# A change to a kernel

A Trainium2 kernel in raw Bass. Each change is traced through the code before it is run; then its result is given, and at the end why.

## The inputs

From the reference program:

~~~python
D_MODEL = 1024
BATCH = 1
SEQ = 512
DEPTH = 2
DEC_BATCH = 8
DEC_SEQ = 8
PAST_LEN = 512
PAGE_SIZE = 128
N_A_LAYERS = DEPTH // 2
N_B_LAYERS = DEPTH - N_A_LAYERS
HGRN_EXPAND = 128
HGRN_HEADS = D_MODEL // HGRN_EXPAND
HGRN_DK = HGRN_EXPAND
HGRN_DV = D_MODEL // HGRN_HEADS
HGRN_FD = HGRN_HEADS * HGRN_DK
HGRN_CHUNK = 64
FOX_HEAD_DIM = 64
FOX_HEADS = D_MODEL // FOX_HEAD_DIM
FOX_SCALE = FOX_HEAD_DIM ** -0.5
Q_BLOCK = 128
D_FF = ((8 * D_MODEL // 3 + 127) // 128) * 128
CONV_W = 3
EPS = 1e-6
kernel_name = "yoco_hgrn2_fox_convffn_step"
~~~

The reference program's inputs, by name, type and shape:

~~~text
x_prompt: float32 [1, 512, 1024]
x_sample: float32 [8, 8, 1024]
cache_k: float32 [40, 128, 16, 64]
cache_v: float32 [40, 128, 16, 64]
cache_logf: float32 [40, 128, 16]
state_hgrn: float32 [1, 8, 8, 128, 128]
state_conv: float32 [2, 8, 2, 2816]
page_table: int32 [8, 4]
norm_mix: float32 [2, 1024]
norm_ffn: float32 [2, 1024]
hgrn_w_in: float32 [1, 1024, 4096]
hgrn_lb_param: float32 [1, 1024]
hgrn_onorm: float32 [1, 128]
hgrn_w_o: float32 [1, 1024, 1024]
kv_norm: float32 [1024]
w_kvf: float32 [1024, 2064]
fox_b_f: float32 [16]
k_norm: float32 [64]
fox_w_qg: float32 [1, 1024, 2048]
q_norm: float32 [1, 64]
fox_w_o: float32 [1, 1024, 1024]
ffn_w_in: float32 [2, 1024, 5632]
ffn_conv_w: float32 [2, 3, 2816]
ffn_conv_b: float32 [2, 2816]
ffn_w_out: float32 [2, 2816, 1024]
~~~

## The kernel

This version passes the check below. Parts that the changes do not touch are left out, as marked.

~~~python
from contextlib import ExitStack
import concourse.bass as bass
from concourse import mybir
F32 = mybir.dt.float32
F32R = mybir.dt.float32r
BF16 = mybir.dt.bfloat16
U8 = mybir.dt.uint8
I32 = mybir.dt.int32
ALU = mybir.AluOpType
ACT = mybir.ActivationFunctionType
AX = mybir.AxisListType
P = 128
SEQ = 512
NSEQ = 8
DSEQ = 8
NS = NSEQ * DSEQ
T = SEQ + NS
HALF = T // 2
DT = 8
# ... lines 20 to 22 left out
CH = 128
NCH = SEQ // CH
PAGES = 4
EPS = 1e-6
LEVELS = [64, 32, 16, 8, 4, 2, 1]
SAMPLE_GRAM = {3: 0, 5: 5, 6: 6, 7: 7}
# ... lines 29 to 31 left out
B_MIX, B_WO0, B_FI0, B_FO0, B_KV, B_QG, B_WO1, B_FI1, B_FO1 = 0, 32, 40, 84, 108, 125, 141, 149, 193
# ... lines 33 to 52 left out
def build(nc, d):
    ctx = ExitStack()
    with ctx:
        def sb(name, shape, dt=F32):
            return ctx.enter_context(nc.sbuf_tensor(name, shape, dt))
        def sem(name):
            return ctx.enter_context(nc.semaphore(name))
# ... lines 60 to 86 left out
        mx = Region("mix")
        oh = mx("oh", [P, DT, T], F32R)
        ol = mx("ol", [P, DT, T], F32R)
        keep = mx("keep", [P, T])
        mean_head = mx("mean_head", [P, P])
        masks = mx("masks", [P, 8, P], U8, 1)
        blk = mx("blk", [P, 8])
        fr = mx("fr", [P, T]); fl = mx("fl", [P, T])
        qr = mx("qr", [P, T]); ql = mx("ql", [P, T])
        gr = mx("gr", [P, T]); gl = mx("gl", [P, T]); gate = mx("gate", [P, T])
        kd0 = fr
        b_ = mx("b", [P, 2, T]); k_ = mx("k", [P, 2, T]); q_ = mx("q", [P, 2, T])
        vT = mx("vT", [P, T])
# ... lines 100 to 107 stand in the diff
        osq = og
        ff = Region("ffn")
        gh = ff("gh", [P, FT, T], F32R)
        glo = ff("glo", [P, FT, T], F32R)
        UW = 2 + SEQ + NSEQ * (2 + DSEQ)
# ... lines 113 to 119 left out
        KT = kv("KT", [P, DT, T])
        Vt = kv("Vt", [P, NCH, 8 * P])
# ... lines 122 to 128 left out
        pg = kv("pg", [1, NSEQ * PAGES], I32)
        gate_log = kv("gate_log", [P, T])
        C = ssq
        t1 = Region("kvt", q_at)
        CL = t1("CL", [P, SEQ]); keep_c = t1("keep_c", [P, T])
# ... lines 134 to 140 left out
        Kd = t3("Kd", [P, DT, T])
        Vd = t3("Vd", [P, PAGES, 8 * P])
        neg_rep = t3("neg_rep", [P, P])
        bfc = t3("bfc", [P, 2 * P + NSEQ * NS], BF16, 2)
        assert t3.at <= x_at + 2 * DT * T * 4
        t4 = Region("att")
        QX = t4("QX", [P, 2, 2, SEQ])
        cX = t4("cX", [4, 2, SEQ], F32R)
        sel = t4("sel", [4, 2, P], F32R)
        Pr = t4("Pr", [P, 2, SEQ]); wide_at = t4.at; PT = t4("PT", [P, 2, NCH, P]); OT = t4("OT", [P, NCH, P])
        Qb = t4("Qb", [P, 8 * 144]); Pd = t4("Pd", [P, T]); PTd = t4("PTd", [P, PAGES + 1, P])
# ... lines 152 to 158 left out
        acc = ctx.enter_context(nc.psum_tensor("acc", [P, 2, 2, 512], F32))
        aux = ctx.enter_context(nc.psum_tensor("aux", [P, 4, 512], F32))
# ... lines 161 to 164 left out
        hi_done, lo_done, block_done, evac = sem("hi_done"), sem("lo_done"), sem("block_done"), sem("evac")
# ... lines 166 to 175 left out
        vT_ps, v_ok, vb_ok, kT_ps, kT_ok = [sem(n) for n in ("vT_ps", "v_ok", "vb_ok", "kT_ps", "kT_ok")]
# ... lines 177 to 184 left out
        ld_kv, pg_in, cl_in, fx_ok, fb_ok, fe_t, flf_ok, c16_ok, f_out, c_scan, rep_ps, c_ok, c_dram = [sem(n) for n in (
            "ld_kv", "pg_in", "cl_in", "fx_ok", "fb_ok", "fe_t", "flf_ok", "c16_ok", "f_out", "c_scan", "rep_ps", "c_ok", "c_dram")]
        gq_ok, kr_ok, ksq_ok, km_ps, kln_ok, krk_ok, kn_ok, v2_ok, v2_ps, vt_ok, z_set = [sem(n) for n in (
# ... lines 188 to 191 left out
        qx_ok, sc_ps, mx_ok, ex_ok, rc_ok, t_ps, pt_ok, pv_ps, ov_ok, u_ps, go_ok, ch_ok, cl_ok = [sem(n) for n in (
            "qx_ok", "sc_ps", "mx_ok", "ex_ok", "rc_ok", "t_ps", "pt_ok", "pv_ps", "ov_ok", "u_ps", "go_ok", "ch_ok", "cl_ok")]
        kd_in, vd_in, kn_in, qb_ok, cc_ok, d_ps, dmx_ok, dex_ok, drc_ok, dpn_ok, dt_ps, dpt_ok, dpv_ps, dgo_ok, zero_ok = [
            sem(n) for n in ("kd_in", "vd_in", "kn_in", "qb_ok", "cc_ok", "d_ps", "dmx_ok", "dex_ok", "drc_ok", "dpn_ok",
# ... lines 196 to 203 left out
        class Pos:
            def __init__(self, b0, i=0, step=0):
                assert step % RAW == 0
                self.b, self.slot, self.lap = b0 + step * i, b0 % RAW, b0 // RAW + (step // RAW) * i
        @block.sync
        def _(sp):
# ... lines 210 to 225 left out
            sp.dma_start(Z[:].rearrange("p a n -> p (a n)")[:, 0:8 * P], d["masks"]).then_inc(ld_mask, 16)
# ... lines 227 to 245 left out
            sp.wait_ge(block_done, B_KV)
# ... lines 247 to 256 left out
            for n in range(NSEQ):
                for j in range(PAGES):
                    sp.dma_start(CL[FOX * n:FOX * n + FOX, P * j:P * j + P], row_of(d["cache_f"], page(n, j)))\
                        .then_inc(cl_in, 16)
# ... lines 261 to 278 left out
            sp.wait_ge(block_done, B_QG)
# ... lines 280 to 285 left out
            sp.wait_ge(block_done, B_WO1)
# ... lines 287 to 293 left out
        def _(act):
            def hi(pos, width=1024):
                wait(act, block_done, pos.b - SPL + 1)
                act.wait_ge(w_in[pos.slot], 16 * pos.lap + 16)
                nc.scalar.activation(w_hi[:, pos.slot % SPL, 0:width], w_raw[:, pos.slot, 0:width], ACT.Copy)\
                    .then_inc(hi_done, 1)
# ... lines 300 to 306 left out
            def gain_hi(dst, m, g):
                nc.scalar.activation(tile_of(dst, m), tile_of(h, m), ACT.Copy, scale=col_of(gains, g + m)).then_inc(x_hi, 1)
            def stats(n):
                act.wait_ge(norm_ps, n + 1)
                nc.scalar.activation(halves(sq[:]), aux[:, 0:2, 0:HALF], ACT.Ln, bias=eps[:, 0:1]).then_inc(ln_done, 1)
# ... lines 312 to 326 left out
            def mixer(t, par, front, rec, tail):
                hd, td = t - 1, t - 2
                if front:
                    hi(Pos(1, t, 4))
# ... lines 331 to 339 left out
                if tail:
                    act.wait_ge(o_ps, td + 1)
                    nc.scalar.activation(osq[:, 0:SEQ], aux[:, 0, :], ACT.Square).then_inc(osq_ok, 1)
                    nc.scalar.activation(osq[:, SEQ:T], aux[:, 1, 0:NS], ACT.Square).then_inc(osq_ok, 1)
# ... lines 344 to 347 left out
                if tail:
                    act.wait_ge(on_ps, td + 1)
                    nc.scalar.activation(orr[:, 0:SEQ], aux[:, 3, :], ACT.Ln, bias=eps[:, 0:1]).then_inc(oln_ok, 1)
                    nc.scalar.activation(orr[:, SEQ:T], aux[:, 1, 64:64 + NS], ACT.Ln, bias=eps[:, 0:1]).then_inc(oln_ok, 1)
                    act.wait_ge(oln_ok, 2 * td + 2)
                    nc.scalar.activation(orr[:], orr[:], ACT.Exp, scale=-0.5).then_inc(orr_ok, 1)
                if front:
                    hi(Pos(2, t, 4))
                    softlog(fr, fl, fr_ok, f_t, t, b_ok, kd0_ok)
                if tail:
                    act.wait_ge(ogg_ok, td + 1)
                    nc.scalar.activation(tile_of(oh, td), og[:], ACT.Copy).then_inc(oh_ok, 1)
# ... lines 360 to 364 left out
                if rec:
                    act.wait_ge(vT_ps, hd + 1)
                    nc.scalar.activation(V[:], aux[:, 3, :].rearrange("p (c s) -> p c s", c=NCH), ACT.Copy).then_inc(v_ok, 1)
                    nc.scalar.activation(Vs[:], aux[0:NS, 2, 0:P], ACT.Copy).then_inc(v_ok, 1)
                if front:
                    hi(Pos(3, t, 4))
                if rec:
# ... lines 372 to 378 stand in the diff
                    rec_exp(hd, 4)
                if front:
                    hi(Pos(4, t, 4))
# ... lines 382 to 394 left out
            for m in range(DT):
                act.wait_ge(ld_h[m], 16)
                gain_hi(xh, m, G_MIX)
                if m == 0:
                    hi(Pos(0))
                square(m, m)
            hi(Pos(1))
            stats(0)
            def stage0():
                hi(Pos(2))
                softlog(fr, fl, fr_ok, f_t, 0)
                hi(Pos(3))
# ... lines 407 to 409 left out
                hi(Pos(4))
# ... lines 411 to 419 left out
            def ffn(layer, b_in, b_out, g_next, n_norm, h_base, s_base):
                n_h0 = h_base
                for m in range(DT):
                    hi(Pos(b_in - 8 + m + 1))
                    out_tile(m, n_h0 + m + 1, None, s_base + m, G_FFN + 8 * layer)
# ... lines 425 to 435 stand in the diff
                                     (a_[:, SEQ:T].rearrange("p (n t) -> p n t", n=NSEQ),
                                      u[:, 2 + SEQ:UW].rearrange("p (n t) -> p n t", n=NSEQ)[:, :, 2:])):
                        nc.scalar.activation(dst, src, ACT.Identity, scale=col_of(gains, cw + 2 * FT + f),
                                             bias=col_of(gains, G_CB + FT * layer + f)).then_inc(c0_ok, 1)
# ... lines 440 to 457 stand in the diff
                        act.wait_ge(h_ok, n_h0 + 8 + m + 1)
                        if g_next is not None:
                            if isinstance(i, int) and m == 0:
# ... lines 461 to 468 left out
            def key_norm(src, p, n):
# ... lines 470 to 472 left out
                nc.scalar.activation(halves(sq[:]), aux[:, 0:2, 0:HALF], ACT.Ln, bias=eps[:, 0:1]).then_inc(kln_ok, 1)
                wait(act, kn_ok, n)
                act.wait_ge(kln_ok, n + 1)
                nc.scalar.activation(sq[:], sq[:], ACT.Exp, scale=-0.5).then_inc(krk_ok, 1)
            def value_out(p, n):
                act.wait_ge(v2_ps, n + 1)
                nc.scalar.activation(Vt[:, :, bass.ds(P * p, P)], aux[:, 3, :].rearrange("p (c s) -> p c s", c=NCH), ACT.Copy)\
                    .then_inc(vt_ok, 1)
                nc.scalar.activation(Vst[0:NS, bass.ds(P * p, P)], aux[0:NS, 2, 0:P], ACT.Copy).then_inc(vt_ok, 1)
            hi(Pos(B_KV + 1))
# ... lines 483 to 489 left out
            def kv_pair(k, p, i, step, first):
                hi(Pos(B_KV + 2 + 2 * k, i, step))
                if not first:
                    value_out(p - 1, p - 1)
                gain_hi(x2h, p, G_MIX + DT)
                hi(Pos(B_KV + 3 + 2 * k, i, step))
                key_norm(KT, p, p)
# ... lines 497 to 523 left out
            def att(i, cur, prev):
                def ex(x):
# ... lines 526 to 528 left out
                    if not (isinstance(i, int) and n < 2):
                        act.wait_ge(t_ps, n - 1)
                    if not (isinstance(i, int) and n < 8):
# ... lines 532 to 534 left out
                def tcopy(x):
# ... lines 536 to 538 left out
                    if not (isinstance(i, int) and n < 2):
                        act.wait_ge(pv_ps, n - 1)
                    nc.scalar.activation(PT[:, x % 2, 0:tb + 1, :],
                                         T_ps[:, 0:P * (tb + 1)].rearrange("p (c s) -> p c s", c=tb + 1), ACT.Copy)\
                        .then_inc(pt_ok, 1)
                if prev:
                    act.wait_ge(dmx_ok, i)
                    if not (isinstance(i, int) and i < 2):
# ... lines 547 to 555 left out
                if prev:
                    act.wait_ge(dt_ps, i)
                    if not (isinstance(i, int) and i < 2):
                        act.wait_ge(dpv_ps, 2 * i - 2)
                    nc.scalar.activation(PTd[:, 0:PAGES, :], D_ps[:, 0, :].rearrange("p (c s) -> p c s", c=PAGES), ACT.Copy)\
                        .then_inc(dpt_ok, 1)
                    nc.scalar.activation(PTd[0:NS, PAGES, :], D_ps[0:NS, 1, 0:P], ACT.Copy).then_inc(dpt_ok, 1)
                if cur:
                    for x in range(2, 8):
                        tcopy(x - 2)
                        ex(x)
                    tcopy(6)
            att(0, True, False)
            act.wait_ge(zero_ok, 6)
            att(1, True, True)
            with act.Fori(1, 4) as i:
                att(2 * i, True, True)
                att(2 * i + 1, True, True)
            att(8, False, True)
            act.wait_ge(go_ok, 8)
            act.wait_ge(dgo_ok, 16)
            for p in range(DT):
                nc.scalar.activation(ah[:, p, :], GT[:, p, :], ACT.Copy).then_inc(ah_ok, 1)
            ffn(1, B_FI1, B_FO1, None, 3, 16, 24)
        @block.vector
        def _(dve):
            def lo(pos, width=1024):
                dve.wait_ge(hi_done, pos.b + 1)
                nc.vector.tensor_tensor(w_lo[:, pos.slot % SPL, 0:width], w_raw[:, pos.slot, 0:width],
                                        w_hi[:, pos.slot % SPL, 0:width].bitcast(F32), ALU.subtract).then_inc(lo_done, 1)
            def gain_lo(dst, src_hi, m, g, n):
                dve.wait_ge(x_hi, n + 1)
                nc.vector.scalar_tensor_tensor(out=tile_of(dst, m), in0=tile_of(h, m), scalar=col_of(gains, g + m),
                                               in1=tile_of(src_hi, m).bitcast(F32), op0=ALU.mult, op1=ALU.subtract)\
                    .then_inc(x_lo, 1)
            def scaled(dst, b, tp, done):
                dve.wait_ge(block_done, b + 1)
                nc.vector.tensor_tensor(halves(dst), acc[:, tp, :, 0:HALF], halves(rms[:]), ALU.mult).then_inc(done, 1)
# ... lines 594 to 597 left out
            def diff(hd, rp, j):
# ... lines 599 to 603 left out
                nc.vector.tensor_tensor(ev[:, :, 1, :], bv[:, :, 1, :], mid.to_broadcast([P, n, m]), ALU.subtract)
                nc.vector.tensor_tensor(ev[:, :, 0, :], mid.to_broadcast([P, n, m]), bv[:, :, 0, :], ALU.subtract)\
                    .then_inc(diff_ok, 1)
            def zed(hd, rp, j):
# ... lines 608 to 611 left out
                nc.vector.tensor_tensor(zv[:, :, 1, :], qv[:, :, 1, :], ev[:, :, 1, :], ALU.mult)
                nc.vector.tensor_tensor(zv[:, :, 0, :], kv[:, :, 0, :], ev[:, :, 0, :], ALU.mult).then_inc(z_ok, 1)
            def take(hd, g):
                wait(dve, gram_used, 8 * hd + g)
                dve.wait_ge(gram_ps, 8 * hd + g + 1)
# ... lines 617 to 623 stand in the diff
                hd, rp, td = t - 1, 1 - par, t - 2
                b0 = 4 * t
                def new_state(c):
                    dve.wait_ge(s1_ps, 2 * td + c + 1)
                    dve.wait_ge(s0_mul, td + 1)
                    s1 = S1[:, 4 * c:4 * c + 4]
                    nc.vector.tensor_tensor(s1, s1, aux[:, 2, :].rearrange("p (n v) -> p n v", n=4), ALU.add)\
                        .then_inc(s1_ok, 1)
                if front:
                    lo(Pos(1, t, 4))
                if rec:
# ... lines 635 to 638 left out
                    pb = b_[:, rp, 0:SEQ].rearrange("p (c s) -> p c s", c=NCH)
                    sbv = b_[:, rp, SEQ:T].rearrange("p (c s) -> p c s", c=NSEQ)
                    wait(dve, kT_ps, hd)
                    nc.vector.tensor_tensor(kd[:, 0:SEQ].rearrange("p (c s) -> p c s", c=NCH),
                                            pb[:, :, CH - 1:CH].to_broadcast([P, NCH, CH]), pb, ALU.subtract)
                    nc.vector.tensor_tensor(kd[:, SEQ:T].rearrange("p (c s) -> p c s", c=NSEQ),
                                            sbv[:, :, DSEQ - 1:DSEQ].to_broadcast([P, NSEQ, DSEQ]), sbv, ALU.subtract)\
# ... lines 646 to 650 left out
                    nc.vector.tensor_tensor(kd[:], kd[:], k_[:, rp], ALU.mult).then_inc(kd_ok, 1)
# ... lines 652 to 655 left out
                if rec:
                    dve.wait_ge(eb_ok, hd + 1)
                    wait(dve, o_ps, hd)
                    nc.vector.tensor_tensor(qd[:], q_[:, rp], eb[:], ALU.mult).then_inc(qd_ok, 1)
                    zed(hd, rp, 1)
                    diff(hd, rp, 2)
                if tail:
                    dve.wait_ge(orr_ok, td + 1)
                    g = gains[:, G_ON:G_ON + 1]
                    nc.vector.scalar_tensor_tensor(out=og[:, 0:SEQ], in0=aux[:, 0, :], scalar=g, in1=orr[:, 0:SEQ],
                                                   op0=ALU.mult, op1=ALU.mult).then_inc(og_ok, 1)
                    nc.vector.scalar_tensor_tensor(out=og[:, SEQ:T], in0=aux[:, 1, 0:NS], scalar=g, in1=orr[:, SEQ:T],
                                                   op0=ALU.mult, op1=ALU.mult).then_inc(og_ok, 1)
                    dve.wait_ge(og_ok, 2 * td + 2)
                    dve.wait_ge(gate_ok, td + 1)
                    nc.vector.tensor_tensor(og[:], og[:], gate[:], ALU.mult).then_inc(ogg_ok, 1)
# ... lines 672 to 684 left out
                if front:
                    logsig(fr, fl, f_t, lf_ok, t)
                    dve.wait_ge(lf_ok, t + 1)
                    nc.vector.tensor_tensor_scan(b_[:, par, :], keep[:], fl[:], 0.0, ALU.mult, ALU.add).then_inc(b_ok, 1)
# ... lines 689 to 699 left out
                if front:
                    lo(Pos(3, t, 4))
# ... lines 702 to 719 left out
                if front:
                    lo(Pos(4, t, 4))
                if rec:
# ... lines 723 to 727 left out
                    dv = aux[:, 3, :].rearrange("p (c v) -> p c v", c=NCH)
                    nc.vector.tensor_copy(S[:, 0], dv[:, 0]).then_inc(s_step, 1)
                    for c in range(1, NCH):
                        dve.wait_ge(s_step, 4 * hd + c)
                        nc.vector.scalar_tensor_tensor(out=S[:, c], in0=S[:, c - 1],
                                                       scalar=eb[:, CH * c + CH - 1:CH * c + CH],
                                                       in1=dv[:, c], op0=ALU.mult, op1=ALU.add).then_inc(s_step, 1)
                    take(hd, 7)
# ... lines 736 to 741 stand in the diff
                if m == 0:
                    lo(Pos(0))
            dve.wait_ge(rms_done, 1)
            dve.wait_ge(ld_const, 80)
            dve.wait_ge(ld_mask, 16)
            nc.vector.tensor_copy(masks[:].rearrange("p a n -> p (a n)"), Z[:].rearrange("p a n -> p (a n)")[:, 0:8 * P])\
# ... lines 748 to 756 left out
            def add_h(m, b, tp, n_h):
                dve.wait_ge(block_done, b + 1)
                nc.vector.tensor_tensor(halves(tile_of(h, m)), halves(tile_of(h, m)), acc[:, tp, :, 0:HALF], ALU.add)\
# ... lines 760 to 762 left out
            def ffn(layer, b_in, b_out, g_next, n_norm, h_base, x_base, t_in, t_out):
                for m in range(DT):
                    lo(Pos(b_in - 8 + m + 1))
                    add_h(m, b_in - 8 + m, (t_in - 8 + m) % 2, h_base + m + 1)
                    gain_lo(xl, xh, m, G_FFN + 8 * layer, x_base + m)
                lo(Pos(b_in + 1))
                dve.wait_ge(rms_done, n_norm + 1)
# ... lines 770 to 781 stand in the diff
                    wait(dve, c2_ok, 2 * n)
                    nc.vector.tensor_tensor(u[:, 2:2 + HALF], acc[:, tp, 0, 0:HALF], rms[:, 0:HALF], ALU.mult)
                    nc.vector.tensor_tensor(u[:, 2 + HALF:2 + SEQ], acc[:, tp, 1, 0:SEQ - HALF], rms[:, HALF:SEQ], ALU.mult)
                    us = u[:, 2 + SEQ:UW].rearrange("p (n t) -> p n t", n=NSEQ)
                    nc.vector.tensor_tensor(us[:, :, 2:], acc[:, tp, 1, SEQ - HALF:HALF].rearrange("p (n t) -> p n t", n=NSEQ),
                                            rms[:, SEQ:T].rearrange("p (n t) -> p n t", n=NSEQ), ALU.mult).then_inc(u_ok, 1)
                    dve.wait_ge(u_ok, n + 1)
                    nc.vector.sem_inc(evac, 1)
                    lo(Pos(b_in + 2 * k + 2, i, 4))
                    cw = G_CW + 3 * FT * layer
                    dve.wait_ge(c0_ok, 2 * n + 2)
                    dve.wait_ge(ubuf_ok, n + 1)
                    at = a_[:, SEQ:T].rearrange("p (n t) -> p n t", n=NSEQ)
                    for j in (1, 0):
                        w = col_of(gains, cw + FT * j + f)
                        nc.vector.scalar_tensor_tensor(out=a_[:, 0:SEQ], in0=u[:, j:j + SEQ], scalar=w, in1=a_[:, 0:SEQ],
                                                       op0=ALU.mult, op1=ALU.add)
                        nc.vector.scalar_tensor_tensor(out=at, in0=us[:, :, j:j + DSEQ], scalar=w, in1=at,
# ... lines 800 to 805 stand in the diff
                    dve.wait_ge(prod_ok, n + 1)
# ... lines 807 to 821 stand in the diff
                        add_h(m, b_out + 3 * m + 2, (t_out + m4) % 2, h_base + 8 + m + 1)
                        if g_next is not None:
                            gain_lo(xl, xh, m, g_next, x_base + 8 + m)
# ... lines 825 to 831 left out
            def key_gain(dst, p, n, g):
                dve.wait_ge(krk_ok, n + 1)
                nc.vector.scalar_tensor_tensor(out=tile_of(dst, p), in0=tile_of(dst, p), scalar=g, in1=sq[:],
                                               op0=ALU.mult, op1=ALU.mult).then_inc(kn_ok, 1)
            lo(Pos(B_KV + 1))
            dve.wait_ge(rms_done, 3)
            dve.wait_ge(block_done, B_KV + 1)
            dve.wait_ge(ld_kv, 64)
            nc.vector.tensor_scalar(gq[:], gains[:, G_Q:G_Q + 1], 0.125, None, ALU.mult).then_inc(gq_ok, 1)
            nc.vector.memset(Vst[:], 0.0).then_inc(z_set, 1)
            nc.vector.tensor_tensor(halves(fx[:]), acc[0:FOX, T_KV % 2, :, 0:HALF], halves(rms[0:FOX, :]), ALU.mult).then_inc(fx_ok, 1)
            dve.wait_ge(fx_ok, 1)
            nc.vector.sem_inc(evac, 1)
            nc.vector.tensor_scalar(fx[:], fx[:], gains[0:FOX, G_BF:G_BF + 1], None, ALU.add).then_inc(fb_ok, 1)
            lo(Pos(B_KV + 2))
# ... lines 847 to 849 left out
            dve.wait_ge(flf_ok, 1)
            nc.vector.tensor_tensor_scan(c16[:], keep_c[0:FOX, :], fx[:], 0.0, ALU.mult, ALU.add).then_inc(c16_ok, 1)
            dve.wait_ge(c16_ok, 1)
# ... lines 853 to 863 stand in the diff
                    lo(Pos(B_KV + 2 + 2 * k, i, step))
                key_raw(KT, p, p, b, (T_KV + 1) % 2)
                gain_lo(x2l, x2h, p, G_MIX + DT, 24 + p)
                lo(Pos(B_KV + 3 + 2 * k, i, step))
                if not (isinstance(p, int) and p < 2):
                    dve.wait_ge(v_out[k], 16 * (i if k == 0 else i))
                scaled(vT2[:, k, :], b + 1, T_KV % 2, v2_ok)
                dve.wait_ge(v2_ok, p + 1)
# ... lines 872 to 877 stand in the diff
                kv_pair(1, 2 * i + 1, i, 4, False)
            dve.wait_ge(gq_ok, 1)
            def qg_pair(k, p, i, step):
                b = B_QG + 2 * p
                lo(Pos(B_QG + 1 + 2 * k, i, step))
                if isinstance(p, int) and p == 0:
# ... lines 884 to 888 left out
                    dve.wait_ge(c_ok, 1)
                key_raw(QT, p, p + 8, b, T_QG % 2)
                lo(Pos(B_QG + 2 + 2 * k, i, step))
# ... lines 892 to 904 left out
            def att(i, cur, prev):
                def mx(x):
                    n = 8 * i + x
                    w = P * (x % 4 + 1)
                    dve.wait_ge(sc_ps, n + 1)
                    nc.vector.tensor_reduce(nm[:, x:x + 1], S_ps(x % 2)[:, 0:w], AX.X, ALU.max, negate=True).then_inc(mx_ok, 1)
                def over(x):
# ... lines 912 to 919 left out
                    nc.vector.tensor_scalar(OT[:, tb, 64 * a:64 * a + 64], O_ps[:, 64 * a:64 * a + 64],
                                            rr[:, x % 8:x % 8 + 1], None, ALU.mult).then_inc(ov_ok, 1)
                def diagonal(hf):
                    dve.wait_ge(dpv_ps, 2 * i - 1 + hf)
                    for a in range(2):
                        r, o = slice(64 * a, 64 * a + 64), 64 * hf + 8 * a
                        g = GT[r, 4 * hf:4 * hf + 4, bass.ds(SEQ + DSEQ * (i - 1), DSEQ)]
                        nc.vector.tensor_tensor(g[:, 0:3, :], O2_ps[r, 0:3 * 144].rearrange("p (k c) -> p k c", c=144)[:, :, o:o + 8],
                                                g[:, 0:3, :], ALU.mult)
                        last = nc.vector.tensor_tensor(g[:, 3, :], O2_ps[r, 3 * 144 + o:3 * 144 + o + 8], g[:, 3, :], ALU.mult)
                    last.then_inc(dgo_ok, 1)
# ... lines 931 to 933 left out
                if cur:
                    mx(0)
                if prev:
# ... lines 937 to 940 left out
                    nc.vector.tensor_scalar(Pd[:], Pd[:], dm[:, 2:3], None, ALU.mult).then_inc(dpn_ok, 1)
                if cur:
                    mx(1)
                if prev:
                    over(-1)
                if cur:
                    nc.vector.tensor_scalar(cc[:], C[:], col_of(seq_col, i), None, ALU.mult).then_inc(cc_ok, 1)
                    mx(2)
                if prev:
                    dve.wait_ge(u_ps, i)
                    g = tile_of(GT, i - 1)[:, 0:SEQ]
                    nc.vector.tensor_tensor(g, U_ps, g, ALU.mult).then_inc(go_ok, 1)
# ... lines 953 to 956 left out
                if cur:
                    mx(3)
                    over(1)
                    mx(4)
                    over(2)
                if prev:
                    diagonal(1)
                if cur:
                    for x in range(5, 8):
# ... lines 966 to 977 stand in the diff
            with dve.Fori(1, 4) as i:
                att(2 * i, True, True)
                att(2 * i + 1, True, True)
# ... lines 981 to 986 left out
        def _(pool):
            def add_square(n):
                pool.wait_ge(sq_done, n + 1)
                nc.gpsimd.tensor_tensor(ssq[:], ssq[:], sq[:], ALU.add).then_inc(ssq_done, 1)
# ... lines 991 to 998 left out
            def mixer(t, par, front, rec, tail):
# ... lines 1000 to 1005 left out
                if rec:
                    pool.wait_ge(g_sig, hd + 1)
                    wait(pool, ogg_ok, hd)
                    nc.gpsimd.tensor_tensor(gate[:], gr[:], gl[:], ALU.mult).then_inc(gate_ok, 1)
# ... lines 1010 to 1012 left out
                if tail:
                    pool.wait_ge(s_step, 4 * td + 4)
                    pool.dma_start(row_of(d["hgrn_p"], td), S[:, NCH - 1]).then_inc(s_out, 16)
# ... lines 1016 to 1018 left out
                if rec:
# ... lines 1020 to 1022 left out
                    e = eb[:, SEQ:T].rearrange("p (n t) -> p n t", n=NSEQ)[:, :, DSEQ - 1:DSEQ]
                    nc.gpsimd.tensor_tensor(S1[:], S0[:], e.to_broadcast([P, NSEQ, P]), ALU.mult).then_inc(s0_mul, 1)
                if front:
                    pool.wait_ge(q_sig, t + 1)
                    nc.gpsimd.tensor_tensor(q_[:, par], qr[:], ql[:], ALU.mult).then_inc(q_ok, 1)
# ... lines 1028 to 1034 stand in the diff
            mixer(0, 0, True, False, False)
            mixer(1, 1, True, True, False)
            with pool.Fori(1, 4) as i:
                mixer(2 * i, 0, True, True, True)
# ... lines 1039 to 1048 left out
            def ffn(layer, b_in, has_next, s_base):
# ... lines 1050 to 1056 left out
                def pair(f):
                    n = FT * layer + f
                    us = u[:, 2 + SEQ:UW].rearrange("p (n t) -> p n t", n=NSEQ)
                    ci = cin[:, bass.ds(16 * f, 16)].rearrange("p (n t) -> p n t", n=NSEQ)
                    wait(pool, c2_ok, 2 * n)
                    nc.gpsimd.tensor_copy(us[:, :, 0:2], ci).then_inc(ubuf_ok, 1)
                    pool.wait_ge(u_ok, n + 1)
                    nc.gpsimd.tensor_copy(cst[:, bass.ds(18 * f, 2)], u[:, SEQ:SEQ + 2]).then_inc(cst_ok, 1)
                    nc.gpsimd.tensor_copy(cst[:, bass.ds(18 * f + 2, 16)].rearrange("p (n t) -> p n t", n=NSEQ),
                                          us[:, :, DSEQ:DSEQ + 2]).then_inc(cst_ok, 1)
                    pool.wait_ge(sil_ok, n + 1)
                    nc.gpsimd.tensor_tensor(sil[:], sil[:], rms[:], ALU.mult).then_inc(silr_ok, 1)
                pair(0)
                with pool.Fori(1, FT) as f:
                    pair(f)
# ... lines 1072 to 1081 left out
            def kv_pair(k, p):
                pool.wait_ge(v2_ok, p + 1)
                pool.dma_start(row_of(d["v_out"], p), vT2[:, k, :]).then_inc(v_out[k], 16)
                pool.wait_ge(kn_ok, p + 1)
                pool.dma_start(row_of(d["k_out"], p), tile_of(KT, p)).then_inc(k_out[k], 16)
# ... lines 1087 to 1098 stand in the diff
                    nc.gpsimd.tensor_copy(QX[r, k, a, :], QT[r, bass.ds(i, 1), 0:SEQ].rearrange("p a n -> p (a n)"))\
                        .then_inc(qx_ok, 1)
            def sample_queries(i):
                wait(pool, d_ps, i)
                for a in range(2):
                    r = slice(64 * a, 64 * a + 64)
                    wait(pool, qx_ok, 2 * i + 2)
                    wait(pool, qb_ok, 2 * i + a)
# ... lines 1107 to 1115 stand in the diff
            pool.wait_ge(zero_ok, 5)
            nc.gpsimd.memset(PTd[:], 0.0).then_inc(zero_ok, 1)
            pool.wait_ge(zero_ok, 6)
            queries(1, 1)
            sample_queries(1)
            with pool.Fori(1, 4) as i:
                for k in range(2):
                    queries(k, 2 * i + k)
                    sample_queries(2 * i + k)
            ffn(1, B_FI1, False, 24)
# ... lines 1126 to 1135 left out
        def _(pe):
            def gemm(pos, tile, tp, kts, rh, rl, first=True, last=True, wait_x=None, mid=None):
                pe.wait_ge(lo_done, pos.b + 1)
                if first:
                    wait(pe, evac, tile - 1)
                sp_ = pos.slot % SPL
                for j, kt in enumerate(kts):
                    if wait_x is not None:
                        pe.wait_ge(wait_x[0], wait_x[1] + kt + 1)
                    for n, (W, X) in enumerate(((w_hi, rl), (w_lo, rh), (w_hi, rh))):
                        for hf in range(2):
                            mm = nc.tensor.matmul(acc[:, tp, hf, 0:HALF], W[:, sp_, 128 * j:128 * j + 128],
                                                  X[:, kt, HALF * hf:HALF * hf + HALF],
                                                  start=(first and j == 0 and n == 0),
                                                  stop=(last and j == len(kts) - 1 and n == 2))
                    if mid is not None and j in mid:
                        mid[j]()
                mm.then_inc(block_done, 1)
            def norm(n, n_ssq):
                pe.wait_ge(ssq_done, n_ssq)
                for hf in range(2):
                    mm = nc.tensor.matmul(aux[:, hf, 0:HALF], mean_all[:], ssq[:, HALF * hf:HALF * hf + HALF],
                                          start=True, stop=True)
                mm.then_inc(norm_ps, 1)
            def gram(hd, rp, g):
                if g == 0:
                    pe.wait_ge(k_ok, hd + 1)
                    pe.wait_ge(q_ok, hd + 1)
                    lhs, rhs = k_[:, rp], q_[:, rp]
                else:
                    pe.wait_ge(z_ok, 7 * hd + g)
                    lhs = rhs = Z[:, (g - 1) % 2]
                wait(pe, gram_used, 8 * hd + g - 1)
                for c in range(NCH):
                    mm = nc.tensor.matmul(aux[:, g % 2, CH * c:CH * c + CH], lhs[:, CH * c:CH * c + CH],
                                          rhs[:, CH * c:CH * c + CH], start=True, stop=True)
                if g in SAMPLE_GRAM:
                    if g == 3:
                        pe.wait_ge(kT_ok, 2 * hd + 2)
# ... lines 1175 to 1181 stand in the diff
                    nc.tensor.transpose(aux[:, 3, CH * c:CH * c + CH], src[:, CH * c:CH * c + CH], ident[:])
                return nc.tensor.transpose(aux[0:NS, 2, 0:P], src[:, SEQ:T], ident[:])
            def mixer(t, par, front, rec, tail):
                hd, rp, td = t - 1, 1 - par, t - 2
# ... lines 1186 to 1197 left out
                def ds():
                    pe.wait_ge(kT_ok, 2 * hd + 2)
                    for c in range(NCH):
                        mm = nc.tensor.matmul(aux[:, 3, CH * c:CH * c + CH], kT[:, c], V[:, c], start=True, stop=True)
                    mm.then_inc(ds_ps, 1)
                def outs():
# ... lines 1204 to 1207 left out
                    for c in range(NCH):
                        o = aux[:, 0, CH * c:CH * c + CH]
                        nc.tensor.matmul(o, V[:, c], A[:, c], start=True, stop=(c == 0))
                        if c:
                            nc.tensor.matmul(o, S[:, c - 1], qd[:, CH * c:CH * c + CH], start=False, stop=True)
                    o = aux[:, 1, 0:NS]
                    for n in range(NSEQ):
                        nc.tensor.matmul(o[:, DSEQ * n:DSEQ * n + DSEQ], S0[:, n], qd[:, SEQ + DSEQ * n:SEQ + DSEQ * (n + 1)],
                                         start=(n == 0), stop=False)
                    nc.tensor.matmul(o, Vs[:], As[:], start=False, stop=True).then_inc(o_ps, 1)
                def state(c):
                    pe.wait_ge(vb_ok, td + 1)
                    wait(pe, s1_ok, 2 * td + c) if c else None
                    nc.tensor.matmul(aux[:, 2, :], kTs[:], Vb[:, 4 * c:4 * c + 4, :], start=True, stop=True).then_inc(s1_ps, 1)
                def onorm():
                    pe.wait_ge(s_step, 4 * td + 4)
                    pe.wait_ge(osq_ok, 2 * td + 2)
                    nc.tensor.matmul(aux[:, 3, :], mean_head[:], osq[:, 0:SEQ], start=True, stop=True)
                    nc.tensor.matmul(aux[:, 1, 64:64 + NS], mean_head[:], osq[:, SEQ:T], start=True, stop=True).then_inc(on_ps, 1)
# ... lines 1227 to 1257 left out
            def ffn(layer, b_in, b_out, t_in, t_out, x_base, n_norm, n_ssq, rh, rl, wait_first):
# ... lines 1259 to 1261 left out
                gemm(Pos(b_in), t_in, t_in % 2, range(DT), xh, xl, wait_x=(x_lo, x_base))
# ... lines 1263 to 1269 left out
                with pe.Fori(0, 2) as i:
                    for m in range(4):
                        for c, kts in enumerate(FO_K):
                            if m == 0:
                                pe.wait_ge(glo_ok, FT * layer + kts[-1] + 1)
                            gemm(Pos(b_out + 3 * m + c, i, 12), t_out + 4 * i + m, (t_out + m) % 2, kts, gh, glo,
                                 first=(c == 0), last=(c == 2))
# ... lines 1277 to 1279 left out
            def key_mean(n):
                pe.wait_ge(ksq_ok, n + 1)
                for hf in range(2):
                    mm = nc.tensor.matmul(aux[:, hf, 0:HALF], pair_mean[:], sq[:, HALF * hf:HALF * hf + HALF], start=True, stop=True)
                mm.then_inc(km_ps, 1)
# ... lines 1285 to 1288 left out
            def kv_pair(k, p, i, step):
                gemm(Pos(B_KV + 1 + 2 * k, i, step), T_KV + 1 + 2 * p, (T_KV + 1) % 2, range(DT), xh, xl)
                if isinstance(p, int) and p == 0:
# ... lines 1292 to 1294 left out
                    nc.tensor.matmul(aux[:, 2, 0:NS], rep16[:], c16[:, SEQ:T], start=True, stop=True).then_inc(rep_ps, 1)
                else:
                    if isinstance(p, int) and p == 1:
                        pe.wait_ge(c_ok, 1)
# ... lines 1299 to 1306 left out
            def qg_pair(k, p, i, step):
                first = isinstance(p, int) and p == 0
                gemm(Pos(B_QG + 2 * k, i, step), T_QG + 2 * p, T_QG % 2, range(DT), x2h, x2l, wait_x=(x_lo, 24) if first else None)
# ... lines 1310 to 1319 left out
            def att(k, i, cur, prev):
# ... lines 1321 to 1329 left out
                def turn_p(x):
# ... lines 1331 to 1333 left out
                    for j in range(tb + 1):
                        mm = nc.tensor.transpose(T_ps[:, P * j:P * j + P], Pr[:, x % 2, P * j:P * j + P], ident[:])
                    mm.then_inc(t_ps, 1)
                def pv(x):
# ... lines 1338 to 1340 left out
                    for j in range(tb + 1):
                        at = P * i if x >= 0 else P * (i - 1)
                        mm = nc.tensor.matmul(O_ps[:, 0:P], PT[:, x % 2, j, :], Vt[:, j, bass.ds(at, P)],
                                              start=(j == 0), stop=(j == tb))
                    mm.then_inc(pv_ps, 1)
                def sample_scores(piece):
# ... lines 1347 to 1355 left out
                    else:
# ... lines 1357 to 1360 left out
                        nc.tensor.matmul(D_ps[:, 1, HALF - NS:HALF], idb,
                                         bfc[:, bass.ds(2 * P + NS * i, NS)], start=False, stop=True).then_inc(d_ps, 1)
                def sample_out(p):
# ... lines 1364 to 1371 left out
                    mm = nc.tensor.matmul(o, Vst[:, P * p:P * p + P], PTd[:, PAGES, :], start=False, stop=True)
                    if p % 4 == 3:
                        mm.then_inc(dpv_ps, 1)
                if cur:
                    pe.wait_ge(qx_ok, 2 * i + 2)
                    pe.wait_ge(cx_in[k], 16 * (i // 2 + 1) if isinstance(i, int) else 8 * i + 16 - 8 * k)
# ... lines 1378 to 1383 left out
                if prev:
                    pe.wait_ge(dpn_ok, i)
                    for j in range(PAGES):
                        nc.tensor.transpose(D_ps[:, 0, P * j:P * j + P], Pd[:, P * j:P * j + P], ident[:])
                    nc.tensor.transpose(D_ps[0:NS, 1, 0:P], Pd[:, SEQ:T], ident[:]).then_inc(dt_ps, 1)
# ... lines 1389 to 1391 left out
                if prev:
# ... lines 1393 to 1395 left out
                    if not (isinstance(i, int) and i < 2):
                        pe.wait_ge(go_ok, i - 1)
                    for j in range(NCH):
                        mm = nc.tensor.transpose(U_ps[:, P * j:P * j + P], OT[:, j, :], ident[:])
                    mm.then_inc(u_ps, 1)
# ... lines 1401 to 1422 left out
                if cur:
                    for x in range(5, 8):
                        sample_scores(x - 4)
                        score(x)
                        turn_p(x - 1)
                        pv(x - 2)
                    sample_scores(4)
            pe.wait_ge(zero_ok, 4)
            pe.wait_ge(ld_mask, 48)
            pe.wait_ge(kn_in, 1)
            pe.wait_ge(vt_ok, 16)
            pe.wait_ge(gt_ok, 8)
            att(0, 0, True, False)
            att(1, 1, True, True)
            with pe.Fori(1, 4) as i:
                att(0, 2 * i, True, True)
# ... lines 1439 to 1441 left out
def consts():
# ... lines 1443 to 1452 left out
    c[0:NS, C_BLK:C_BLK + 8] = (i[:NS, None] // 8 == i[None, :8])
# ... lines 1454 to 1462 left out
def kernel(**inputs):
# ... lines 1464 to 1473 left out
    x = np.concatenate([v["x_prompt"].reshape(SEQ, -1), v["x_sample"].reshape(NS, -1)]).T.reshape(DT, P, T)
# ... lines 1475 to 1487 left out
    cc, masks = consts()
# ... lines 1489 to 1544 left out
~~~

## The check

Each version is built for the chip and then run in the instruction-level simulator with its race detector on. The run must end, and the outputs must be finite and agree with the reference within bounds. A version can fail by a data race, a semaphore race, a deadlock, NaN or inf, wrong values, a read of memory that it has not written, or a refusal by the build. The simulator fills memory that was never written with NaN and refuses most reads of bytes that still belong to an earlier tile.

## Change 1, to the kernel above

~~~diff
--- before.py
+++ after.py
@@ -100,8 +100,8 @@
         eb = mx("eb", [P, T]); qd = mx("qd", [P, T]); kd = mx("kd", [P, T])
         E = mx("E", [P, 2, T]); Z = mx("Z", [P, 2, T])
         A = mx("A", [P, NCH, P]); As = mx("As", [NS, NS])
-        V = mx("V", [P, NCH, P]); Vs = mx("Vs", [NS, P]); Vb = mx("Vb", [NS, NSEQ, P])
-        kT = mx("kT", [P, NCH, P]); kTs = mx("kTs", [NS, P])
+        V = mx("V", [P, NCH, P]); Vs = mx("Vs", [NS, P]); Vb = mx("Vb", [P, NSEQ, P])
+        kT = mx("kT", [P, NCH, P]); kTs = mx("kTs", [P, P])
         S = mx("S", [P, NCH, P])
         S0 = mx("S0", [P, NSEQ, P]); S1 = mx("S1", [P, NSEQ, P])
         orr = mx("orr", [P, T]); og = mx("og", [P, T])
@@ -372,7 +372,7 @@
                     rec_exp(hd, 3)
                     act.wait_ge(kT_ps, hd + 1)
                     nc.scalar.activation(kT[:], aux[:, 3, :].rearrange("p (c s) -> p c s", c=NCH), ACT.Copy).then_inc(kT_ok, 1)
-                    nc.scalar.activation(kTs[:], aux[0:NS, 2, 0:P], ACT.Copy).then_inc(kT_ok, 1)
+                    nc.scalar.activation(kTs[0:NS, :], aux[0:NS, 2, 0:P], ACT.Copy).then_inc(kT_ok, 1)
                 if front:
                     softlog(qr, ql, qr_ok, q_t, t, q_ok)
                 if rec:
@@ -425,11 +425,9 @@
                 hi(Pos(b_in + 1))
                 stats(n_norm)
                 nc.scalar.preload_act_table_set("silu_and_others")
-                def pair(k, i, first):
+                def pair(k, i):
                     f = 2 * i + k
                     n = FT * layer + f
-                    if not first:
-                        hi(Pos(b_in + 2 * k + 1, i, 4))
                     act.wait_ge(u_ok, n + 1)
                     cw = G_CW + 3 * FT * layer
                     for dst, src in ((a_[:, 0:SEQ], u[:, 2:2 + SEQ]),
@@ -440,18 +438,19 @@
                     hi(Pos(b_in + 2 * k + 2, i, 4))
                     act.wait_ge(c2_ok, 2 * n + 2)
                     nc.scalar.activation(sil[:], a_[:], ACT.Silu).then_inc(sil_ok, 1)
+                    hi(Pos(b_in + 2 * k + 3, i, 4))
                     act.wait_ge(prod_ok, n + 1)
                     nc.scalar.activation(tile_of(gh, f), sil[:], ACT.Copy).then_inc(gh_ok, 1)
-                pair(0, 0, True)
-                pair(1, 0, False)
+                pair(0, 0)
+                pair(1, 0)
                 with act.Fori(1, FT // 2) as i:
-                    pair(0, i, False)
-                    pair(1, i, False)
+                    pair(0, i)
+                    pair(1, i)
                 nc.scalar.preload_act_table_set("natural_log_exp_and_others")
                 def body(i, last):
                     for m4 in range(4):
                         for c in range(3):
-                            if not (last and m4 == 3 and c == 2):
+                            if not (last and m4 == 3 and c == 2) and not (isinstance(i, int) and i == m4 == c == 0):
                                 nxt = (c + 1) % 3
                                 hi(Pos(b_out + 3 * m4 + c + 1, i, 12), 128 * len(FO_K[nxt]) if not (m4 == 3 and c == 2) else 1024)
                         m = 4 * i + m4
@@ -617,7 +616,7 @@
                 nc.vector.sem_inc(taking, 1)
                 mk = masks[:, g:g + 1, :]
                 if g in SAMPLE_GRAM:
-                    nc.vector.copy_predicated(As[:], masks[0:NS, SAMPLE_GRAM[g], 0:NS], aux[0:NS, 2, 0:NS])
+                    nc.vector.copy_predicated(As[:], masks[0:NS, SAMPLE_GRAM[g], 0:NS], aux[0:NS, 2, P - NS:P])
                 nc.vector.copy_predicated(A[:], mk.to_broadcast([P, NCH, P]),
                                           aux[:, g % 2, :].rearrange("p (c s) -> p c s", c=NCH)).then_inc(gram_used, 1)
             def mixer(t, par, front, rec, tail):
@@ -736,6 +735,8 @@
             nc.vector.memset(eps[:], EPS).then_inc(setup, 1)
             nc.vector.memset(A[:], 0.0)
             nc.vector.memset(As[:], 0.0)
+            nc.vector.memset(kTs[NS:P, :], 0.0)
+            nc.vector.memset(Vb[NS:P], 0.0)
             dve.wait_ge(ld_gain, 16)
             for m in range(DT):
                 gain_lo(xl, xh, m, G_MIX, m)
@@ -770,12 +771,10 @@
                 dve.wait_ge(s_out, 16 * HEADS)
                 dve.wait_ge(s1_out, 16 * HEADS)
                 nc.vector.memset(u[:, 0:2], 0.0)
-                def pair(k, i, first):
+                def pair(k, i):
                     f = 2 * i + k
                     n = FT * layer + f
                     b = b_in + 2 * f
-                    if not first:
-                        lo(Pos(b_in + 2 * k + 1, i, 4))
                     tp = (t_in) % 2
                     dve.wait_ge(block_done, b + 1)
                     wait(dve, cst_ok, 2 * n)
@@ -800,6 +799,7 @@
                                                        op0=ALU.mult, op1=ALU.add).then_inc(c2_ok, 1)
                         if j == 1:
                             dve.wait_ge(c2_ok, 2 * n + 1)
+                    lo(Pos(b_in + 2 * k + 3, i, 4))
                     dve.wait_ge(silr_ok, n + 1)
                     dve.wait_ge(block_done, b + 2)
                     nc.vector.tensor_tensor(halves(sil[:]), acc[:, 1 - tp, :, 0:HALF], halves(sil[:]), ALU.mult).then_inc(prod_ok, 1)
@@ -807,15 +807,15 @@
                     nc.vector.sem_inc(evac, 1)
                     dve.wait_ge(gh_ok, n + 1)
                     nc.vector.tensor_tensor(tile_of(glo, f), sil[:], tile_of(gh, f).bitcast(F32), ALU.subtract).then_inc(glo_ok, 1)
-                pair(0, 0, True)
-                pair(1, 0, False)
+                pair(0, 0)
+                pair(1, 0)
                 with dve.Fori(1, FT // 2) as i:
-                    pair(0, i, False)
-                    pair(1, i, False)
+                    pair(0, i)
+                    pair(1, i)
                 def body(i, last):
                     for m4 in range(4):
                         for c in range(3):
-                            if not (last and m4 == 3 and c == 2):
+                            if not (last and m4 == 3 and c == 2) and not (isinstance(i, int) and i == m4 == c == 0):
                                 nxt = (c + 1) % 3
                                 lo(Pos(b_out + 3 * m4 + c + 1, i, 12), 128 * len(FO_K[nxt]) if not (m4 == 3 and c == 2) else 1024)
                         m = 4 * i + m4
@@ -853,11 +853,6 @@
             nc.vector.tensor_copy(c16h[:], c16[:]).then_inc(ch_ok, 1)
             dve.wait_ge(ch_ok, 1)
             nc.vector.tensor_tensor(c16l[:], c16[:], c16h[:].bitcast(F32), ALU.subtract).then_inc(cl_ok, 1)
-            dve.wait_ge(cl_in, 16 * NSEQ * PAGES)
-            nc.vector.tensor_tensor_scan(C[:, 0:SEQ], keep_c[:, 0:SEQ], CL[:], 0.0, ALU.mult, ALU.add).then_inc(c_scan, 1)
-            dve.wait_ge(c_scan, 1)
-            dve.wait_ge(rep_ps, 1)
-            nc.vector.tensor_scalar(C[:, SEQ:T], aux[:, 2, 0:NS], C[:, SEQ - 1:SEQ], None, ALU.add).then_inc(c_ok, 1)
             def kv_pair(k, p, i, step, first):
                 b = B_KV + 1 + 2 * p
                 if not first:
@@ -872,6 +867,11 @@
                 nc.vector.sem_inc(evac, 1)
                 key_gain(KT, p, p, gains[:, G_K:G_K + 1])
             kv_pair(0, 0, 0, 4, True)
+            dve.wait_ge(cl_in, 16 * NSEQ * PAGES)
+            nc.vector.tensor_tensor_scan(C[:, 0:SEQ], keep_c[:, 0:SEQ], CL[:], 0.0, ALU.mult, ALU.add).then_inc(c_scan, 1)
+            dve.wait_ge(c_scan, 1)
+            dve.wait_ge(rep_ps, 1)
+            nc.vector.tensor_scalar(C[:, SEQ:T], aux[:, 2, 0:NS], C[:, SEQ - 1:SEQ], None, ALU.add).then_inc(c_ok, 1)
             kv_pair(1, 1, 0, 4, False)
             with dve.Fori(1, 4) as i:
                 kv_pair(0, 2 * i, i, 4, False)
@@ -966,12 +966,10 @@
                         mx(x)
                         over(x - 2)
             dve.wait_ge(block_done, B_WO1)
-            nc.vector.memset(QX[64:P, 0, 0, :], 0.0)
-            nc.vector.memset(QX[0:64, 0, 1, :], 0.0).then_inc(zero_ok, 1)
-            nc.vector.memset(Qb[:], 0.0).then_inc(zero_ok, 1)
             dve.wait_ge(ld_mask, 48)
             nc.vector.tensor_copy(bfc[:], wide[:, 0:2 * P + NSEQ * NS]).then_inc(zero_ok, 1)
             nc.vector.tensor_copy(sel[:].rearrange("p a n -> p (a n)"), wide[0:4, 2 * P + NSEQ * NS:]).then_inc(zero_ok, 1)
+            nc.vector.memset(Qb[:], 0.0).then_inc(zero_ok, 1)
             dve.wait_ge(gt_ok, 8)
             att(0, True, False)
             att(1, True, True)
@@ -1028,7 +1026,7 @@
                 if rec:
                     pool.wait_ge(v_ok, 2 * hd + 2)
                     wait(pool, s1_ps, 2 * hd)
-                    nc.gpsimd.tensor_tensor(Vb[:], Vs[:].unsqueeze(1).to_broadcast([NS, NSEQ, P]),
+                    nc.gpsimd.tensor_tensor(Vb[0:NS], Vs[:].unsqueeze(1).to_broadcast([NS, NSEQ, P]),
                                             blk[0:NS, :].unsqueeze(2).to_broadcast([NS, NSEQ, P]), ALU.mult).then_inc(vb_ok, 1)
             pool.dma_start(S0[:].rearrange("p n v -> p (n v)"), d["s0"][0]).then_inc(s0_in, 16)
             pool.wait_ge(ld_const, 80)
@@ -1087,12 +1085,18 @@
             with pool.Fori(0, 4) as i:
                 kv_pair(0, 2 * i)
                 kv_pair(1, 2 * i + 1)
+            pool.wait_ge(block_done, B_QG)
+            nc.gpsimd.tensor_copy(Kd[:, :, SEQ:T], KT[:, :, SEQ:T]).then_inc(kn_in, 1)
             pool.wait_ge(block_done, B_WO1)
             pool.wait_ge(c_dram, 32)
-            pool.wait_ge(zero_ok, 4)
+            pool.wait_ge(kn_in, 1)
+            nc.gpsimd.memset(QX[:, 0], 0.0).then_inc(zero_ok, 1)
             def queries(k, i):
                 wait(pool, sc_ps, 8 * (i - 1))
                 pool.dma_start(cX[:, k, :], d["c_row"][bass.ds(2 * i, 2)].rearrange("h e n -> (h e) n")).then_inc(cx_in[k], 16)
+                if isinstance(i, int) and i == 0:
+                    pool.wait_ge(kn_ok, 9)
+                    pool.wait_ge(zero_ok, 1)
                 for a in range(2):
                     r = slice(64 * a, 64 * a + 64)
                     wait(pool, qx_ok, 2 * i + a)
@@ -1107,9 +1111,7 @@
                     nc.gpsimd.tensor_copy(Qb[r, :].rearrange("p (k c) -> p k c", c=144)[:, :, 8 * a:8 * a + 8],
                                           QT[r, :, bass.ds(SEQ + DSEQ * i, DSEQ)]).then_inc(qb_ok, 1)
             queries(0, 0)
-            pool.wait_ge(qx_ok, 2)
-            nc.gpsimd.tensor_copy(Kd[:, :, SEQ:T], KT[:, :, SEQ:T]).then_inc(kn_in, 1)
-            pool.wait_ge(kn_in, 1)
+            pool.wait_ge(zero_ok, 4)
             sample_queries(0)
             pool.wait_ge(qb_ok, 2)
             nc.gpsimd.memset(QX[:, 1], 0.0).then_inc(zero_ok, 1)
@@ -1175,7 +1177,7 @@
                         lhs, rhs = k_[:, rp], q_[:, rp]
                     elif g > 5:
                         pe.wait_ge(gram_used, 8 * hd + g)
-                    mm = nc.tensor.matmul(aux[0:NS, 2, 0:NS], lhs[:, SEQ:T], rhs[:, SEQ:T], start=True, stop=True)
+                    mm = nc.tensor.matmul(aux[0:NS, 2, 0:P], lhs[:, SEQ:T], rhs[:, T - P:T], start=True, stop=True)
                 mm.then_inc(gram_ps, 1)
             def turn(src):
                 for c in range(NCH):
~~~

### Trace

1. The hunks in order.
 - Region: `Vb` and `kTs` go from NS to P partitions, free sizes unchanged.
 - ACT mixer: `kTs[0:NS, :]` is written.
 - ACT ffn: `hi(b_in + 2k + 1)` moves from the pair's start to `hi(b_in + 2k + 3)` after Silu. The first `body` step is skipped.
 - DVE `take`: reads aux bank 2, columns `P - NS:P`.
 - DVE setup: memsets of `kTs[NS:P]`, `Vb[NS:P]`.
 - DVE ffn: the same move for `lo`, and the same skip.
 - DVE KV: the `C` scan (`c_scan`, `rep_ps`, `c_ok`) moves after `kv_pair(0, 0, ...)`.
 - DVE attention: `QX` memsets removed, `Qb` memset moved last (`zero_ok`).
 - Pool: `Vb[0:NS]`; the `Kd` copy moved early (`kn_in`); memset of `QX[:, 0]`; waits on `kn_ok` 9, `zero_ok` 1, `zero_ok` 4.
 - PE `gram`: sample product is `aux[0:NS, 2, 0:P]` with `rhs[:, T - P:T]`.

2. Tall `Vb` and `kTs`. Can rows 64 to 127 hold NaN? `state` reads `kTs[:]` and `Vb[:, 4*c:4*c+4, :]`, so K is now 128. Rows 64 to 127 come from the two new DVE memsets, rows 0 to 63 from ACT and Pool as before. The memsets carry no increment, but later DVE instructions such as `gain_lo` and `lo` do, and PE waits on `lo_done` for block 0 long before the first `state` at t = 2. The PSUM page of the Trainium skill calls the VectorE queue strict FIFO, and `u` likewise carries one increment on its last write. Zero rows add nothing. Both memsets start at partition 64 on SBUF float32, which is legal. A fewer-partition tensor already reserves its bytes on all partitions, so space does not grow. Closed.

3. Sample gram. `lhs[:, SEQ:T]` gives 64 output rows, and `rhs[:, 448:576]` gives 128 columns. The wanted product with columns 512 to 575 lands in output columns 64 to 127, which is `P - NS:P`. Could columns 64 to 127 of bank 2 still be in use? At g = 3 PE waits `kT_ok >= 2*hd + 2`, so the transposed keys in `aux[0:NS, 2, 0:P]` have been copied out. `state` and `new_state` use the full bank, so they already overlapped the old columns 0 to 63. For g = 6 the wait is `gram_used >= 8*hd + 6`, covering take 5. The extra `rhs` columns 448 to 511 are already read by the chunk c = 3 matmul. Closed by those waits.

4. ffn blocks. FT = 2816 / 128 = 22, so i runs 0 to 10. Pair (0, 0) makes b_in + 2 and b_in + 3; pair (1, 0) makes +4 and +5; pair (0, 5) makes +22 and +23; pair (1, 10) makes +44 and +45, which are b_out and b_out + 1. The skipped `body` step at i = m4 = c = 0 is b_out + 1, so each block is made once provided body 0 is called with a plain integer; those calls are left out. Its width is now 1024 instead of `128 * len(FO_K[1])`; `FO_K` is left out, and any surplus columns are not used by the gemm's `kts`.

5. Does the new place deadlock? With b = b_in + 2f, DVE `lo(b + 3)` needs `hi_done >= b + 4`. ACT reaches that `hi` after Silu, which needs `c2_ok >= 2n + 2`, incremented by DVE before the `lo`. The `hi` waits on `block_done >= b + 3 - SPL + 1`. If SPL is 2 this is b + 2, so gate block b + 1 must finish; its `lo` was made in the preceding pair, and its accumulator was freed by the preceding gate `evac`. `sil_ok` is incremented before the new `hi`, so Pool can produce `silr_ok`. No cycle appears; the value of SPL is left out.

6. `C` scan. `kv_pair(0, 0)` on DVE uses `KT`, `vT2`, `sq`, and blocks B_KV + 1 and + 2. PE emits `rep_ps` in its own pair 0 and waits `c_ok >= 1` only when `p == 1`, so PE can finish pair 0 without `c_ok`, and DVE then scans. `aux[:, 2, 0:NS]` remains until PE passes that `c_ok` wait. `C` is `ssq`; `rms_done >= 3` precedes it as before. SP's lines 261 to 278 are left out, so a `c_ok` wait there cannot be judged.

7. `Kd` copy. It waits `block_done >= B_QG`, so the KV gemms have read `xh` and `xl`. Pool's last `kv_pair` waited `kn_ok >= 8`, so all eight `KT` tiles are final. `kn_in` has one printed increment, and both PE and Pool wait for 1. It closes as far as printed; the start of the region that holds `Kd` is left out.

8. `zero_ok`, the old accounting. DVE made increments 1 to 4: `QX`, `Qb`, `bfc`, `sel`. Pool waited for 4 before making 5, then for 5 before making 6. Each waited value therefore named one definite set of increments.

9. `zero_ok`, the new accounting. Pool runs `nc.gpsimd.memset(QX[:, 0], 0.0).then_inc(zero_ok, 1)`. DVE runs the `bfc` copy, the `sel` copy and the `Qb` memset, each with `.then_inc(zero_ok, 1)`. The total is 1 + 3 = 4, so PE's `zero_ok, 4` and Pool's own `zero_ok, 4` need all four; the next increment, on `QX[:, 1]`, follows Pool's wait for 4. Those waits close.

10. Does Pool's new `pool.wait_ge(zero_ok, 1)` in `queries(0, 0)` identify Pool's memset? Pool reaches the memset after `block_done >= B_WO1`, `c_dram >= 32` and `kn_in >= 1`. DVE reaches the `bfc` copy after its own work, `block_done >= B_WO1` and `ld_mask >= 48`. No printed DVE line before `bfc` waits on the memset, `qx_ok` or anything Pool produces from it. No printed Pool line makes the memset wait for `bfc` either. So either engine may make the value 1.

11. Could another wait restore the order? Between the memset and the wait stand `cX`'s DMA issue and `kn_ok >= 9`. `kn_ok` comes from DVE's first `QT` tile, before `bfc`, and says nothing about the memset. If `bfc` or `sel` completes first, `zero_ok >= 1` passes while the memset may be unfinished, and the copy into `QX[r, 0, a, :]` follows. The same Q7 core serves the same partitions in both instructions, so the bytes may well come out right. The wait is nevertheless met by different, unordered increments. SP's lines around the `wide` load for `ld_mask` are left out, but only a wait there on Pool's memset would order the two.

12. Remaining place: `QX[:, 0]` and `cX` are now written after `block_done >= B_WO1` without DVE's later `zero_ok`. What they alias is left out, so overlap with the tail of the query and gate phase cannot be decided. `kn_ok >= 9` covers `QT` tile 0, and `zero_ok >= 4` covers the other tiles before `sample_queries(0)`, since DVE's increments follow its query work.

13. Weighing. The widened matmuls, moved splits and moved scan close on printed waits. The fault is `zero_ok >= 1`, which Pool's memset and DVE's `bfc` copy can each satisfy with nothing ordering them. It exists on every schedule as an ambiguous wait, whatever bytes result. A data race on `QX` or an aliased tile is only a possible second. The forecast is a semaphore race on `zero_ok`.

Verdict before the run: it fails with a semaphore race (chance of passing: 14 in 100).

### Result

The version failed with a semaphore race.

~~~text
SemaphoreRace: DVE (I-4424) increments semaphore 252:zero_ok from 1 to 2 and is not ordered after Pool (I-5585)'s wait for it >= 1, which can be met by Pool (I-5581) (incremented it to 1) and also by this update: on hardware the wait may pass after either.
~~~

## Trying a fix

Steps 10 and 11 found this fault. Pool's I-5581 is the QX[:, 0] memset (0 to 1), I-5585 the wait for 1 in queries, and DVE's I-4424 the bfc copy (1 to 2). A wait for 4 counts the memset and all three DVE increments.

~~~diff
--- before.py
+++ after.py
@@ -1097,5 +1097,5 @@
                 if isinstance(i, int) and i == 0:
                     pool.wait_ge(kn_ok, 9)
-                    pool.wait_ge(zero_ok, 1)
+                    pool.wait_ge(zero_ok, 4)
                 for a in range(2):
                     r = slice(64 * a, 64 * a + 64)
~~~

Exactly four increments precede the fifth, which Pool itself makes after this wait, so the value 4 names one set. DVE's three need nothing from queries(0, 0), and the version before the change waited for 4 ahead of that call too, so no deadlock is expected. The remaining risk is a hidden data race from the early QX, cX or Kd writes; the failed run had already made the QX memset and DVE's bfc copy, which speaks against most of it. Chance of passing: 80 in 100.

The patched version passed the check.

The run confirms that the wait for 4 passes the check; it was not run on a chip. The patch cures the fault but adds more order than needed: the first query copies now also wait for DVE's `bfc`, `sel` and `Qb`, which gives up the early start that the change gave them. A semaphore of its own for the `QX[:, 0]` memset would keep it. The later `pool.wait_ge(zero_ok, 4)` is now redundant.

## Why change 1 failed

The rule is the race detector's: where each increment is 1, as on `zero_ok` here, an increment that a wait did not count is safe only when it is ordered after the wait or after the increments that the wait counted. DVE's first increment was ordered after neither. Before the change Pool waited for 4, the full total of DVE's increments, ahead of these copies.

Harm on a chip is unclear. Copy `a = 0` starts at partition 0, like the memset, so the same cores serve it. Copy `a = 1` starts at 64, on other cores, but waits for `qx_ok` 1, which by the GPSIMD page of the Trainium skill needs all eight cores.

The trace in hindsight. The trace's forecast was right, and steps 10 and 11 decided it.

Step 11 is false in "The same Q7 core serves the same partitions in both instructions". That holds for copy `a = 0`. Copy `a = 1` starts at partition 64, so its core 0 serves partitions 64 to 79, which core 4 served in the memset; what separates them is the wait for `qx_ok` 1.

Steps 4, 5, 6, 7 and 12 rested partly on left-out lines, step 5 also on a guess of SPL as 2. The patched version keeps the moved splits, scan and `Kd` copy, so the check accepts them. Its pass also answers step 12's question about the earlier `QX[:, 0]` and `cX` writes, as far as the simulator goes: both still stand ahead of the patched wait.

To carry over. When a change moves a producer to another engine but keeps its semaphore, or adds a wait on a shared semaphore, list every engine that increments it. For each wait, above all one for less than the full total, check that every increment it does not count is ordered after the wait or after the increments that it counts. The counted increments need no order among themselves, as the wait for 4 shows.
